# Two-layer transformer with pooling, sliding-window and memory attention, squared MLP

A Trainium2 kernel in Tile, and a series of changes to it. Each change is traced through the code, then its result is given.

The kernel loads 1024 tokens, transposes them into eight `h` tiles and runs two layers. Layer 0 mixes by pooling and layer 1 by sliding-window attention (`swa`), both beside attention over 256 memory rows (`mem_attn`), and each layer ends in an MLP. TensorE multiplies high and low float32r parts in `mm3`, which calls `tick`; `tick` resumes generator tasks, at most two of them attention tiles, and so decides where their instructions stand in the written order. Tile places every semaphore and hands out the slots of each tag, and outside special sections its scheduler may move ready work ahead. At the start `banks` holds eight one-bank tiles live at once, two of them `tr`; since the Trainium skill's page "PSUM — Partial Sum Buffer" gives eight banks per partition, `tr` has exactly two slots.

## The inputs

The reference program's inputs, by name, type and shape:

~~~text
x: float32 [1, 1024, 1024]
mem: float32 [1, 256, 1024]
norm_mix: float32 [2, 1024]
w_in: float32 [2, 1024, 1024]
pool_w: float32 [1, 4, 192, 192]
pool_scale: float32 [1, 768]
kv_norm: float32 [1024]
w_kv: float32 [1024, 512]
k_norm: float32 [64]
q_norm: float32 [1, 64]
sinks: float32 [1, 12]
mem_norm: float32 [2, 1024]
w_mem_kv: float32 [2, 1024, 512]
mem_q_norm: float32 [2, 64]
mem_k_norm: float32 [2, 64]
w_out: float32 [2, 1024, 1024]
norm_mlp: float32 [2, 1024]
w_up: float32 [2, 1024, 4096]
w_down: float32 [2, 4096, 1024]
~~~

## The kernel

This version passes the check below. Parts that the changes do not touch are left out, as marked.

~~~python
from contextlib import ExitStack
from types import SimpleNamespace
import concourse.bass as bass
import concourse.tile as tile
from concourse import mybir
from concourse.masks import make_identity
from concourse._compat import with_exitstack
F32 = mybir.dt.float32
F32R = mybir.dt.float32r
AF = mybir.ActivationFunctionType
ALU = mybir.AluOpType
AX = mybir.AxisListType
PSUM = bass.MemoryType.PSUM
DRAM = bass.MemoryType.DRAM
P = 128
D = 1024
S = 1024
HALF = 512
NK = D // P
NT = S // P
DFF = 4096
FB = 1024
AHEAD = 0
WAHEAD = 2
NFB = DFF // FB
MEMLEN = 256
NH = 12
EPS = 1e-6
GB = 9
NF = 3.5
HB = 1
QB = 2
SB = [3, 4]
YB = [2, 2]
FAR = 3.0e38
# ... lines 36 to 59 left out
):
    nc = tc.nc
    x2, mem2, out2 = x[0], mem[0], out[0]
    def pool(name, bufs, **kw):
        return ctx.enter_context(tc.tile_pool(name=name, bufs=bufs, **kw))
# ... lines 65 to 79 left out
    def open_scope(*pools):
        z.stack = ExitStack()
        for name, bufs in pools:
            setattr(z, name, z.stack.enter_context(tc.tile_pool(name=name, bufs=bufs)))
    def open_mixing(l):
        open_scope(("qsp", 4), ("sp", SB[l]), ("ptp", 4), ("mkp", 1), ("ysp", YB[l]), ("hrp", HB), *([("rbp", 2), ("dp", 1)] if l == 0 else []))
    def open_mlp():
        open_scope(("wap", 4), ("rbp", 2), ("sqp", QB))
    def close_scope():
        z.stack.close()
    open_mixing(0)
    def h_tile(shape=None, dtype=F32):
        return hp.tile(shape or [P, S], dtype, tag="h", name="h")
    def g_tile(shape=None, dtype=F32):
        return gp.tile(shape or [P, S], dtype, tag="g", name="g")
    def x_tile(shape=None, dtype=F32R):
        return xp.tile(shape or [P, 2, HALF], dtype, tag="x", name="x")
    def t_tile(shape=None):
        return tp.tile(shape or [P, HALF], F32, tag="t", name="t")
    def y_tile(shape=None):
        return z.ysp.tile(shape or [P, HALF], F32, tag="ys", name="ys")
    def s_tile(shape):
        return z.sp.tile(shape, F32, tag="s", name="s")
    def mm_tile():
        return mmps.tile([P, HALF], F32, tag="mm", name="mm")
    def tr_tile():
        return trps.tile([P, HALF], F32, tag="tr", name="tr")
    def sps_tile():
        return sps.tile([P, HALF], F32, tag="sps", name="sps")
    def pv_tile():
        return pvps.tile([P, 4, P], F32, tag="pv", name="pv")
    def small(n, tag):
        return sm.tile([P, n], F32, tag=tag, name=tag)
    ident = cst.tile([P, P], F32, name="ident")
    make_identity(nc, ident)
    ones = cst.tile([P, 1], F32, name="ones")
    nc.gpsimd.memset(ones, 1.0)
    ones_row = cst.tile([1, P], F32, name="ones_row")
    nc.gpsimd.memset(ones_row, 1.0)
    blk2 = cst.tile([P, 2], F32, name="blk2")
    nc.gpsimd.memset(blk2, 0.0)
    nc.gpsimd.memset(blk2[0:64, 0:1], 1.0)
    nc.gpsimd.memset(blk2[64:P, 1:2], 1.0)
    mhalf = cst.tile([P, 16], F32, name="mhalf")
    nc.gpsimd.memset(mhalf, -0.5)
    invcnt = cst.tile([P, 4, 16], F32, name="invcnt")
    for wi in range(4):
        w = 2 << wi
        for t in range(w):
            nc.gpsimd.memset(invcnt[:, wi, t:(t + 1) if t < w - 1 else 16], 1.0 / (t + 1))
    dist = cst.tile([P, P], F32, name="dist")
    nc.gpsimd.iota(dist, pattern=[[-1, P]], base=0, channel_multiplier=1, allow_small_or_imprecise_dtypes=True)
    below = t_tile([P, P])
    nc.gpsimd.memset(below, 0.0)
    nc.gpsimd.affine_select(out=below, in_=below, compare_op=ALU.is_ge, fill=float(P), base=0,
                            pattern=[[-1, P]], channel_multiplier=1)
    nc.vector.tensor_tensor(dist, dist, below, op=ALU.add)
    causal = cst.tile([P, 2, P], mybir.dt.uint8, name="causal")
    nc.vector.tensor_scalar(causal, below.rearrange("p (a k) -> p a k", a=1).broadcast_to([P, 2, P]), 0.0, None,
                            op0=ALU.is_equal)
    mix_rows = t_tile()[0:16, 0:P]
    vec_rows = t_tile()[0:52, 0:P]
    sink_row = cst.tile([1, NH], F32, name="sink_row")
    def load_gains():
        nc.scalar.dma_start(out=mix_rows, in_=norm_mix.rearrange("l (k p) -> (l k) p", p=P))
    def load_vectors():
        for r0, ap in ((0, norm_mlp), (24, mem_norm)):
            nc.sync.dma_start(out=vec_rows[r0:r0 + 16, :], in_=ap.rearrange("l (k p) -> (l k) p", p=P))
        nc.sync.dma_start(out=vec_rows[16:24, :], in_=kv_norm.rearrange("(k p) -> k p", p=P))
        nc.sync.dma_start(out=vec_rows[40:46, :], in_=pool_scale.rearrange("l (k p) -> (l k) p", p=P))
        for r0, n, ap in ((46, 1, k_norm.rearrange("(a d) -> a d", a=1)), (47, 1, q_norm), (48, 2, mem_q_norm),
                          (50, 2, mem_k_norm)):
            nc.sync.dma_start(out=vec_rows[r0:r0 + n, :].rearrange("r (e d) -> r e d", e=2),
                              in_=ap.rearrange("r (e d) -> r e d", e=1).broadcast_to([n, 2, 64]))
        nc.sync.dma_start(out=sink_row, in_=sinks)
    active, waiting = [], []
    def spawn(gen, delay=0.0):
        active.append([delay, gen])
    def step(task):
        try:
            task[0] = next(task[1])
            return True
        except StopIteration:
            return False
    def tick(us):
        for task in list(active):
            task[0] -= us
            if task[0] <= 0 and not step(task):
                active.remove(task)
        while waiting and len(active_tiles()) < 2:
            task = [0.0, waiting.pop(0), True]
            active.append(task)
# ... lines 172 to 174 left out
    def launch(tiles, delay):
        def run():
            waiting.extend(tiles)
            return
            yield
        spawn(run(), delay)
    def active_tiles():
        return [t for t in active if len(t) == 3]
    def drain(tiles_too=True):
        while active or (tiles_too and waiting):
            tick(0.65)
    def split(src, dst, gain=None):
        hi, lo = dst[:, 0], dst[:, 1]
        if gain is None:
# ... lines 189 to 193 left out
    def fetch_unit(srcs, nk):
        raw = rawp.tile([P, nk, P], F32, tag="raw", name="raw")
        for cs, ap in srcs:
            nc.sync.dma_start(out=raw[:, :, cs], in_=ap.rearrange("(k p) n -> p k n", p=P))
        return raw
    def load_unit(srcs, nk, gain=None):
        return split_unit(fetch_unit(srcs, nk), nk, gain)
    def split_unit(raw, nk, gain=None):
        parts = []
        for k0 in range(0, nk, 4):
# ... lines 204 to 208 left out
            w = wp.tile([P, 2, 4, P], F32R, tag="w", name="w")
# ... lines 210 to 212 left out
    ALL = slice(0, P)
    def mm3(ps, wsel, asel, ks, us=0.65):
        n = len(ks)
        for i, k in enumerate(ks):
            w0, w1 = wsel(k, 0), wsel(k, 1)
            a0, a1 = asel(k, 0), asel(k, 1)
            nc.tensor.matmul(ps, w0, a0, start=i == 0, stop=False)
            nc.tensor.matmul(ps, w0, a1, start=False, stop=False)
            nc.tensor.matmul(ps, w1, a0, start=False, stop=i == n - 1)
            tick(us)
    def transpose4(dst_ps, srcs):
        for i, s in enumerate(srcs):
            nc.tensor.transpose(dst_ps[:, i * P:(i + 1) * P], s, ident)
    def rows_of(col, j0):
        ps = tr_tile()
        transpose4(ps, [col[:, j0 + j:j0 + j + 1].broadcast_to([P, P]) for j in range(4)])
        return ps
    class Norm:
        def __init__(self, rows=True):
            self.rows = rows
            self.acc, self.last = [None, None], [None, None]
            self.col = sm.tile([P, NT], F32, tag="rstd", name="rstd")
            self.r2 = sm.tile([P, NT], F32, tag="rstd2", name="rstd2")
            self.rowb = [None, None]
        def add(self, hf, src, last, eng=None):
# ... lines 238 to 241 left out
            sq = z.sqp.tile([P, HALF], F32, tag="sq", name="sq")
# ... lines 243 to 245 left out
            else:
                (eng or nc.gpsimd).tensor_tensor(self.acc[hf], self.acc[hf], sq, op=ALU.add)
        def finish(self, hf):
            def run():
                yield NF
                ps = tr_tile()
                for j in range(4):
                    for i, part in enumerate((self.acc[hf], self.last[hf])):
                        nc.tensor.matmul(ps[:, j:j + 1], part[:, j * P:(j + 1) * P], ones, start=i == 0, stop=i == 1)
                yield from self.from_sum(hf, ps[:, 0:4])
            spawn(run())
        def from_sum(self, hf, ss):
            v = small(4, "v4")
            nc.vector.tensor_scalar(v, ss, 1.0 / D, EPS, op0=ALU.mult, op1=ALU.add)
            c = self.col[:, 4 * hf:4 * hf + 4]
            nc.gpsimd.tensor_tensor(c, v, mhalf[:, 0:4], op=ALU.pow)
            r2 = self.r2[:, 4 * hf:4 * hf + 4]
            nc.vector.scalar_tensor_tensor(r2, c, 1.0 / 64, c, op0=ALU.mult, op1=ALU.mult)
            if self.rows:
                yield 2.0
                ps = rows_of(self.col, 4 * hf)
                self.rowb[hf] = z.rbp.tile([P, HALF], F32, tag="rb", name="rb")
                nc.scalar.activation(self.rowb[hf], ps, AF.Copy)
    def hs(hf):
        return slice(hf * HALF, (hf + 1) * HALF)
    hd = [dr.tile([P, S], F32, name=f"hd{n}") for n in range(NK)]
    h = [None] * NK
    xs = [[None] * NK, [None] * NK]
    def xsel(hf):
        return lambda k, s: xs[hf][k][:, s]
    def load_x(nrm, between):
        for n in range(NK):
            h[n] = h_tile()
        xsum = small(NT, "xsum")
        toks = []
        load_gains()
        for t in range(NT):
            xt = g_tile()
            nc.sync.dma_start(out=xt, in_=x2[t * P:(t + 1) * P, :])
            toks.append(xt)
            if t == 1:
                between()
            if t == 7:
                load_vectors()
        def half(hf):
            tk = toks[4 * hf:4 * hf + 4]
            if hf == 0:
                banks = [tr_tile(), tr_tile(), mm_tile(), mm_tile(), mm_tile(), sps_tile(), sps_tile(), pv_tile().rearrange("p a t -> p (a t)")]
                for j in range(4):
                    for n in range(NK):
                        nc.tensor.transpose(banks[n][:, j * P:(j + 1) * P], tk[j][:, n * P:(n + 1) * P], ident)
            for n in range(NK):
                if hf == 0:
# ... lines 299 to 307 left out
                else:
                    nc.vector.tensor_copy(h[n][:, hs(hf)], ps)
                eng = nc.gpsimd if n % 3 == 1 else nc.vector
                eng.tensor_tensor(m[:, 1], h[n][:, hs(hf)], m[:, 0].bitcast(F32), op=ALU.subtract)
                if hf == 1:
                    nc.sync.dma_start(out=hd[n], in_=h[n])
                yield 0.6
        def finish():
            for hf in range(2):
                for j in range(4):
                    t = 4 * hf + j
                    nc.scalar.activation(toks[t], toks[t], AF.Square, accum_out=xsum[:, t:t + 1])
                    yield 1.2
                yield from nrm.from_sum(hf, xsum[:, 4 * hf:4 * hf + 4])
        return half, finish
    memT = []
    def load_mem():
        mtok = []
        for j in range(2):
            mt = g_tile([P, D])
            nc.sync.dma_start(out=mt, in_=mem2[j * P:(j + 1) * P, :])
            mtok.append(mt)
        msum = small(2, "msum")
# ... lines 331 to 345 left out
    memkv_d = dr.tile([P, 1024], F32, name="memkv_d")
    def mem_layer(l, alloc):
        kt = g_tile()
        kv = kt[:, 0:512]
        vt = g_tile()[:, 0:512] if l == 1 else z.mkp.tile([P, 512], F32, tag="mkv", name="mkv")
# ... lines 351 to 357 left out
        def asel(k, s):
            return ms[k // 2][:, s, k % 2, :]
# ... lines 360 to 379 left out
        def v_tail(u, y):
            yield 0.7
            bp = tr_tile()
            for j in range(2):
                nc.tensor.transpose(bp[:, j * P:(j + 1) * P], y[:, j * P:(j + 1) * P], ident)
            dst = vt.rearrange("p (j f) -> p j f", j=2)[:, :, (u - 2) * P:(u - 1) * P]
            nc.vector.tensor_copy(dst, bp[:, 0:MEMLEN].rearrange("p (j f) -> p j f", j=2))
# ... lines 387 to 396 left out
    def stack_keys(src, hi, lo):
        for e in range(2):
            ln = slice(64 * e, 64 * e + 64)
            nc.scalar.activation(hi[e][ln], src[ln], AF.Copy)
            nc.vector.tensor_tensor(lo[e][ln], src[ln], hi[e][ln].bitcast(F32), op=ALU.subtract)
    def clear_other(t):
        for e in range(2):
            nc.gpsimd.memset(t[64 - 64 * e:P - 64 * e, :, e, :].bitcast(F32), 0.0)
    def mem_keys(kv):
        hi = z.mkp.tile([P, 2, 2, MEMLEN], F32R, tag="mkh", name="mkh")
        lo = z.mkp.tile([P, 2, 2, MEMLEN], F32R, tag="mkl", name="mkl")
# ... lines 408 to 414 left out
    def query_stack(key, chunks, n):
        if n % 2 == 0:
            c = slice(n * P, n * P + 2 * P)
            out_ = []
            for q in chunks:
                st = z.qsp.tile([P, 2, 2 * P], F32R, tag="qs", name="qs")
# ... lines 421 to 424 left out
    def scores(ps, st, n, khi, klo):
        t = slice((n % 2) * P, (n % 2 + 1) * P)
        nc.tensor.matmul(ps, st[:, 0, t], khi, start=True, stop=False)
        nc.tensor.matmul(ps, st[:, 0, t], klo, start=False, stop=False)
        nc.tensor.matmul(ps, st[:, 1, t], khi, start=False, stop=True)
    def mem_weights(l, u, raw=None):
        if raw is None:
            raw = fetch_unit([(ALL, w_in[l][:, 768 + u * P:768 + (u + 1) * P])], NK)
        return split_unit(raw, NK, g_mix[l])
    def mem_queries(wsel, u, hf, nrm, rm, q, late=0.0):
        ps = mm_tile()
        mm3(ps, wsel, xsel(hf), range(NK))
        nc.scalar.activation(q[:, hs(hf)], ps, AF.Copy)
        spawn(head_stats(q[:, hs(hf)], hf, nrm, rm[:, 4 * hf:4 * hf + 4, 2 * u:2 * u + 2]), late)
    def begin(gen):
        task = [0.0, gen]
        if step(task):
            active.append(task)
    def head_stats(y, hf, nrm, dst):
# ... lines 444 to 447 left out
        for j in range(4):
            nc.tensor.matmul(st[:, 2 * j:2 * j + 2], sq[:, j * P:(j + 1) * P], blk2, start=True, stop=True)
        sv = st[:, 0:8].rearrange("p (j a) -> p j a", a=2)
        v = sm.tile([P, 4, 2], F32, tag="hv", name="hv")
        r2b = nrm.r2[:, 4 * hf:4 * hf + 4].rearrange("p (j a) -> p j a", a=1).broadcast_to([P, 4, 2])
        rb = nrm.col[:, 4 * hf:4 * hf + 4].rearrange("p (j a) -> p j a", a=1).broadcast_to([P, 4, 2])
        nc.vector.tensor_tensor(v, sv, r2b, op=ALU.mult)
        nc.vector.tensor_scalar(v, v, EPS, None, op0=ALU.add)
        pw = sm.tile([P, 4, 2], F32, tag="hpw", name="hpw")
        nc.gpsimd.tensor_tensor(pw, v, mhalf[:, 0:8].rearrange("p (j a) -> p j a", a=2), op=ALU.pow)
        nc.vector.tensor_tensor(dst, pw, rb, op=ALU.mult)
    def pt_from(i, ps):
        pt = z.ptp.tile([P, ps.shape[1]], F32, tag="pt", name="pt")
        if i % 2:
            nc.scalar.activation(pt[:, 0:ps.shape[1]], ps, AF.Copy)
        else:
            nc.vector.tensor_copy(pt[:, 0:ps.shape[1]], ps)
        return pt
    def mem_attn(key, n, mk, vt, mq, rm, od):
        if n % 2 == 0:
            query_stack(key, mq, n)
            yield 1.27
        qs = query_stack(key, mq, n)
        khi, klo = mk
        sums = small(4, "msums")
        rinv = small(4, "mrinv")
        ss = []
        for j in range(2):
            s = s_tile([P, 2, MEMLEN])
            ss.append(s)
            s_ps = sps.tile([P, 2, 256], F32, tag="sps", name="sps")
            scores(s_ps, qs[j], n, khi[:, j], klo[:, j])
            m = small(2, "mm2")
            nc.vector.tensor_reduce(m, s_ps, axis=AX.X, op=ALU.max)
            nm = small(2, "nm2")
            nc.vector.scalar_tensor_tensor(nm, m, -1.0, rm[:, n, 2 * j:2 * j + 2], op0=ALU.mult, op1=ALU.mult)
            for e in range(2):
                nc.scalar.activation(s[:, e, :], s_ps[:, e, :], AF.Exp, bias=nm[:, e:e + 1],
                                     scale=rm[:, n, 2 * j + e:2 * j + e + 1],
                                     accum_out=sums[:, 2 * j + e:2 * j + e + 1])
            nc.vector.reciprocal(rinv[:, 2 * j:2 * j + 2], sums[:, 2 * j:2 * j + 2])
            nc.vector.tensor_tensor(s, s, rinv[:, 2 * j:2 * j + 2].rearrange("p (e o) -> p e o", o=1)
                                    .broadcast_to([P, 2, MEMLEN]), op=ALU.mult)
        yield 3.61
        pts = {}
        for j in range(2):
            ps = tr_tile()
            transpose4(ps, [ss[j][:, e, b * P:(b + 1) * P] for e in range(2) for b in range(2)])
            for e in range(2):
                pts[e, j] = pt_from(e, ps[:, 2 * e * P:2 * (e + 1) * P])
        yield 0.91
        pv = pv_tile()
        for j in range(2):
            for b in range(2):
                for e in range(2):
                    c0 = b * 256 + (2 * j + e) * 64
                    nc.tensor.matmul(pv[64 * e:64 * e + 64, j, :], vt[:, c0:c0 + 64],
                                     pts[e, j][:, b * P:(b + 1) * P], start=b == 0, stop=b == 1)
        o = z.hrp.tile([P, 3, P], F32, tag="hr", name="hr")
        nc.scalar.activation(o[:, 0:2, :], pv[:, 0:2, :], AF.Copy)
        hf, c = n // 4, slice((n % 4) * P, (n % 4 + 1) * P)
        nc.sync.dma_start(out=od[hf][:, 0:2, c], in_=o[:, 0:2, :])
    def remix(od, i, hf, alloc=t_tile):
        t = alloc([P, HALF])
        nc.sync.dma_start(out=t, in_=od[hf][:, i, :])
        m = x_tile()
        split(t, m)
        return m
    ORDER = (1, 2, 6, 5, 3, 7, 4)
    EARLY, W_AHEAD, LOOK, FULL = 2, 3, 16, 2.5
    LO, SUM2, CPY = 0.605, 1.137, 0.54
    class Weights:
        def __init__(self, w, r0, c0, flip=0):
            self.w, self.r0, self.c0, self.flip = w, r0, c0, flip
            self.a = {}
        def load(self, n, k):
            if (n, k) not in self.a:
                t = self.a[n, k] = z.wap.tile([P, 4, HALF], F32, tag="wa", name="wa")
                r = self.r0 + (k ^ self.flip) * HALF
                nc.sync.dma_start(out=t, in_=self.w[r:r + HALF, self.c0 + n * HALF:self.c0 + (n + 1) * HALF]
                                  .rearrange("(k p) n -> p k n", p=P))
        def at(self, n, k, p):
            self.load(n, k)
            return self.a[n, k][:, :, p * P:(p + 1) * P]
    LOADS = ((0, 0), (0, 1), (1, 0), (1, 1))
    RAW = {1: (0, 0), 2: (0, 1), 4: (1, 1), 5: (1, 0), 6: (0, 0), 7: (0, 0), 3: (0, 1)}
    def split_hi(src, dst):
        nc.scalar.activation(dst[:, 0], src, AF.Copy)
    def split_lo(src, dst):
        nc.vector.tensor_tensor(dst[:, 1], src, dst[:, 0].bitcast(F32), op=ALU.subtract)
    class Piece:
        __slots__ = ("due", "emit", "dve", "act", "pre", "gap", "x", "w", "slot")
        def __init__(self, due, emit, dve=0.0, act=0.0, pre=(), gap=1, x=0, w=0):
            self.due, self.emit, self.dve, self.act, self.pre, self.gap = due, emit, dve, act, pre, gap
            self.x, self.w, self.slot = x, w, None
    x_live, turn = [0], [0]
    WP = 5
    def bank_tile(kind):
        if kind == 0:
            return mm_tile()
        if kind == 1:
            return sps_tile()
        return pv_tile().rearrange("p a t -> p (a t)")
    class Stream:
# ... lines 552 to 562 left out
        def stationary(self):
            turn[0] += 1
            return wp.tile([P, 2, 4, P], F32R, tag="w", name="w") if turn[0] % 5 else g_tile([P, 2, 4, P], F32R)
        def piece(self, *args, **kw):
            p = Piece(*args, **kw)
            self.pieces.append(p)
            return p
        def loads(self, wt, first):
            rel, self.releases = self.releases[:4], self.releases[4:]
            out_ = {}
            for j, nk in enumerate(LOADS):
                pre = [rel[j]] if rel else []
                out_[nk] = self.piece(max(first - 3, 0) if rel else -1, lambda nk=nk: wt.load(*nk), pre=pre)
            return out_
        def next_weights(self, wt, ws):
            n = len(self.units)
            ld = self.loads(wt, n)
            for j in range(2):
                hi, lo, box = self.split_pieces(n - 1 + j, lambda j=j: wt.at(j, 0, 0),
                                                self.stationary, [ld[j, 0]], w=1)
                lo.emit = lambda j=j, box=box, lo=lo.emit: (lo(), ws.update({(j, 0): box[0]}))
        def split_pieces(self, due, src, make, pre, x=0, w=0):
            box = []
            def hi():
                box.append(make())
                split_hi(src(), box[0])
# ... lines 589 to 596 left out
        def add_block(self, wt, b, fin, evac, pairs=range(4), cached=None, store=None, alloc=x_tile, b_in_x=False,
# ... lines 598 to 600 left out
            T = {}
# ... lines 602 to 613 left out
                        def fetch(c=c, step=step, m=m):
                            t = step.win[c] = alloc([P, 2, HALF], F32R)
                            nc.sync.dma_start(out=t.bitcast(F32), in_=cached[m][c])
# ... lines 617 to 627 left out
                        def src(n=n, t=t, kk=kk, i=i, m=m):
                            return (T["t1", kk][0] if m == 5 else b(n, t, kk))[:, i, :]
                        def make(step=step, c=c):
                            step.win[c] = alloc([P, 2, HALF], F32R)
                            return step.win[c]
# ... lines 633 to 686 left out
        def sums(self, m, b, fin, T, wins, first):
            for kk in range(2):
# ... lines 689 to 696 left out
                elif m == 5:
                    box = T["t1", kk] = []
                    def t1(kk=kk, box=box):
                        box.append(rawp.tile([P, 2, HALF], F32, tag="raw", name="raw"))
                        tt(nc.vector, box[0], b(1, 1, kk), b(0, 0, kk), ALU.subtract)
# ... lines 702 to 705 left out
        def freed(self, due, after):
            def emit():
                x_live[0] -= 1
            self.piece(due, emit, pre=after, gap=1)
        def met(self, r):
            if isinstance(r, Piece):
                return r.slot
            if callable(r):
                return -99 if r() else None
            return self.events.get(r)
        def can(self, q):
            return all(self.can(r) if isinstance(r, Piece) and r.slot is None else self.met(r) is not None
                       or isinstance(r, Piece) for r in q.pre)
# ... lines 719 to 728 left out
        def ready(self, q, i):
            return all(self.met(r) is not None and self.met(r) + (q.gap if isinstance(r, Piece) else 1) <= i
                       for r in q.pre)
        def fill(self, i):
            left = []
            for q in self.pieces:
# ... lines 735 to 800 left out
    def tt(eng, out_, a, b, op):
        eng.tensor_tensor(out_, a, b, op=op)
    def accumulate(done, at):
        def evac(st, m, p, ps, slot):
            def acc(n, t, final=False):
                c = h[4 * n + p][:, hs(at(t))]
                nc.vector.tensor_tensor(c, ps, c, op=ALU.add)
                st.load[0] += LO
                if final and done:
                    done(st, 4 * n + p, at(t), slot)
            acc(*{1: (0, 0), 2: (0, 0, True), 6: (1, 0), 5: (1, 1), 3: (0, 1, True), 7: (1, 1, True), 4: (1, 0, True)}[m])
        return evac
    def mlp(l, nrm, gain, wt0, ws, hook, then=None):
        store = {m: [dr.tile([P, 2, HALF], F32, name=f"win{l}_{m}_{c}") for c in range(4)] for m in ORDER}
        st = Stream(w_live=2)
        st.then = then
        def hid_at(hid, n, t, p):
            if hid[n][t][p // 2] is None:
                hid[n][t][p // 2] = g_tile([P, 2, HALF])
            return hid[n][t][p // 2][:, p % 2, :]
        def grid():
            return [[[None] * 2 for _ in range(2)] for _ in range(2)]
# ... lines 823 to 825 left out
            def square():
                nc.scalar.activation(c, c, AF.Square)
                st.load[1] += CPY
                st.events["fin", blk, n, t, p] = st.now
# ... lines 830 to 870 left out
                        def square(r=r, n=n):
                            nc.scalar.activation(r, r, AF.Square)
                            st.events["fin", 0, n, hf, 0] = st.now
# ... lines 874 to 881 left out
            def half_w(n=n):
                ws[n, 1] = split_w(wt0.at(n, 1, 0))
# ... lines 884 to 890 left out
                    def norm(t=t, k2=k2, i=i, k=k):
                        if i == 0:
                            xb[k2 // 2][t][k2 % 2] = x_tile([P, 2, HALF], F32)
                        nc.vector.scalar_tensor_tensor(xb[k2 // 2][t][k2 % 2][:, i, :], h[k][:, hs(t)], gain[:, k:k + 1],
                                                       nrm.rowb[t], op0=ALU.mult, op1=ALU.mult)
# ... lines 896 to 911 left out
    def split_w(src, st=Stream):
        w = st.stationary(None)
        split(src, w)
        return w
    def reload(n):
        h[n] = h_tile()
        nc.sync.dma_start(out=h[n], in_=hd[n])
    def mixed(nrm, gain):
        return lambda st, n, hf, slot: after_mix(n, hf, nrm, gain)
    def after_mix(n, hf, nrm, gain):
        src = h[n][:, hs(hf)]
        xs[hf][n] = x_tile()
        split(src, xs[hf][n], gain[:, n:n + 1])
        nrm.add(hf, src, n == NK - 1)
        if n == NK - 1:
            nrm.finish(hf)
    nrm = Norm()
    first = []
    half_x, finish_x = load_x(nrm, lambda: first.append(fetch_unit([(ALL, w_in[0][:, 768:768 + P])], NK)))
    cols = cst.tile([P, 68], F32, name="cols")
    def to_cols(c0, rows):
        n = rows.shape[0]
        vps = tr_tile()
        nc.tensor.transpose(vps[:, 0:n], rows, ident[0:n, 0:n])
        nc.vector.tensor_copy(cols[:, c0:c0 + n], vps[:, 0:n])
    g_mix = [cols[:, 0:8], cols[:, 8:16]]
    g_mlp = [cols[:, 16:24], cols[:, 24:32]]
# ... lines 939 to 941 left out
    kg = cst.tile([P, 3], F32, name="kg")
    nsink_b = cst.tile([P, NH], F32, name="nsink_b")
    sink_p = cst.tile([P, 2, 6], F32, name="sink_p")
    rm = sm.tile([P, NT, 4], F32, tag="rm", name="rm")
    mq = [h_tile() for _ in range(2)]
    def spread_vectors():
        to_cols(16, vec_rows)
        nc.vector.scalar_tensor_tensor(kg[:, 0:1], cols[:, 62:63], -0.125, cols[:, 63:64], op0=ALU.mult, op1=ALU.mult)
        nc.vector.scalar_tensor_tensor(kg[:, 1:3], cols[:, 64:66], 0.125, cols[:, 66:68], op0=ALU.mult, op1=ALU.mult)
        ps = tr_tile()
        nc.tensor.matmul(ps[:, 0:NH], ones_row, sink_row, start=True, stop=True)
        nc.vector.tensor_scalar(nsink_b, ps[:, 0:NH], -1.0, None, op0=ALU.mult)
        nc.vector.tensor_copy(sink_p.rearrange("p a (i e) -> p a e i", e=2),
                              ps[:, 0:NH].rearrange("p (a e i) -> p a e i", a=2, e=2))
    to_cols(0, mix_rows)
    mqw = [mem_weights(0, 0, first[0])]
    for _ in half_x(0):
        pass
    spawn(half_x(1), 3.0)
    mqw.append(mem_weights(0, 1))
    for hf in range(2):
        for u in range(2):
            mem_queries(mqw[u], u, hf, nrm, rm, mq[u], 14.0)
            if (u, hf) == (1, 0):
                spread_vectors()
        if hf == 0:
            load_mem()
            spawn(finish_x(), 1.0)
    mem1 = mem_layer(1, g_tile)
    memkv, memv = mem_layer(0, g_tile)
    drain(False)
    for i in range(2):
        nc.scalar.dma_start(out=memkv_d[:, i * 512:(i + 1) * 512], in_=mem1[i])
    memk = mem_keys(memkv)
    od_m = [dr.tile([P, 2, HALF], F32, name=f"od_m{hf}") for hf in range(2)]
    launch([mem_attn(0, n, memk, memv, mq, rm, od_m) for n in range(NT)], 2.94)
    mixb = [[[None] * 2 for _ in range(2)] for _ in range(2)]
    def mix_at(c, hf):
        q = mixb[1 - c // 4][1 - hf]
        kk = c % 4 // 2
        if q[kk] is None:
            q[kk] = x_tile([P, 2, HALF], F32)
        return q[kk][:, c % 2, :]
    PARTS = [[(0, P, 0)], [(0, 64, 0), (64, P, 1)], [(0, P, 1)], [(0, P, 2)], [(0, 64, 2), (64, P, 3)], [(0, P, 3)]]
    d_t = [[None] * 6, [None] * 6]
    def main_unit0(c):
        u = h_tile()
        parts = PARTS[c]
        levels = [g_tile() if c > 2 else h_tile() for _ in range(parts[-1][2] + 1)]
        wsel = load_unit([(ALL, w_in[0][:, c * P:(c + 1) * P])], NK, g_mix[0])
        for hf in range(2):
            ps = mm_tile()
            mm3(ps, wsel, xsel(hf), range(NK))
            nc.vector.tensor_tensor(u[:, hs(hf)], ps, nrm.rowb[hf], op=ALU.mult)
            pool_diff(c, hf, u, levels)
    def pool_diff(c, hf, u, levels):
        parts = PARTS[c]
        t0, t1 = hf * HALF, (hf + 1) * HALF
        cur, lo_lane = u, 0
        for lev, nxt in enumerate(levels):
            sh = 1 << lev
            ln = slice(lo_lane, P)
# ... lines 1004 to 1012 left out
        if (c, hf) == (1, 1):
            d = z.dp.tile([P, 2, HALF], F32R, tag="d", name="d")
# ... lines 1015 to 1028 left out
    BLK = {(0, 0): 0, (0, 1): 1, (1, 0): 2, (1, 1): 3, (1, 2): 4, (2, 1): 5, (2, 2): 6}
    def pool_mix_weights(pr):
        raw = h_tile([P, 7, P])
        nc.gpsimd.memset(raw, 0.0)
# ... lines 1033 to 1044 left out
        return raw
    def pool_mix(pr, wsel):
        for oc in (2, 1, 0):
            ics = [i for i in (2, 1, 0) if (i, oc) in BLK]
# ... lines 1049 to 1071 left out
    st.add_block(Weights(w_out[0], 0, 0, 1), lambda n, t, kk: mixb[n][t][kk], lambda n, t, kk: [],
                 accumulate(mixed(nrm, g_mlp[0]), lambda t: 1 - t), alloc=g_tile)
    wt0, ws0 = Weights(w_up[0], 0, 0), {}
    st.next_weights(wt0, ws0)
# ... lines 1076 to 1078 left out
    def last0(st, n, hf, slot):
        st.piece(slot + LOOK - 1, lambda: last0_split(n, hf), dve=1.2, act=1.1, x=1)
    def last0_split(n, hf):
# ... lines 1082 to 1087 left out
        if hf == (1 if n < NK // 2 else 0):
            nc.scalar.dma_start(out=hd[n], in_=h[n])
    mqw, mq_raw = [], []
    def mem_ahead(stage):
        if stage:
            mqw.append(mem_weights(1, 0, mq_raw[0]))
        else:
            mq_raw.append(fetch_unit([(ALL, w_in[1][:, 768:768 + P])], NK))
# ... lines 1096 to 1101 left out
    memkv = t_tile()
    nc.sync.dma_start(out=memkv, in_=memkv_d[:, 0:512])
    memv = z.mkp.tile([P, 512], F32, tag="mkv", name="mkv")
    nc.sync.dma_start(out=memv, in_=memkv_d[:, 512:1024])
    memk = mem_keys(memkv)
    rm = sm.tile([P, NT, 4], F32, tag="rm", name="rm")
    mq = [h_tile() for _ in range(2)]
    mqw.append(mem_weights(1, 1))
    for u in range(2):
        for hf in (1, 0):
            mem_queries(mqw[u], u, hf, nrm, rm, mq[u])
    od_m = [dr.tile([P, 2, HALF], F32, name=f"od_n{hf}") for hf in range(2)]
    launch([mem_attn(1, n, memk, memv, mq, rm, od_m) for n in range(NT)], 3.5)
    bias, spare = [], []
    def build_bias(after):
        for heads in (range(0, 8), range(8, NH)):
            t = g_tile([P, 8, P])
            spare[:] = [t[:, 4:8, :]]
            for i, head in enumerate(heads):
                slope = 2.0 ** (-8.0 * (head + 1) / NH)
                ins = nc.gpsimd.tensor_scalar(t[:, i, :], dist, slope, 1.0, op0=ALU.mult, op1=ALU.mult)
                tc.add_manual_dep(
                    ins.ins, after.ins.name,
                    mybir.DependencyInfo(mybir.DependencyClass.Sync, mybir.DependencyReason.DATA),
                    reason="late")
                bias.append(t[:, i, :])
    def head_unit(weights, gain, kgain, dst):
        wsel = load_unit(weights, NK, gain)
        last = []
        def tail(hf, ps):
            y = y_tile()
            last.append(nc.scalar.activation(y, ps, AF.Copy))
            r = sm.tile([P, 4, 2], F32, tag="hr8", name="hr8")
            yield from head_stats(y, hf, nrm, r)
            rb = t_tile([P, 8, 64])
            nc.vector.tensor_copy(rb, r.rearrange("p j (a o) -> p (j a) o", o=1).broadcast_to([P, 8, 64]))
            yield 3.12
            bp = tr_tile()
            transpose4(bp, [rb[:, 2 * j:2 * j + 2, :].rearrange("p a o -> p (a o)") for j in range(4)])
            if kgain is None:
                nc.vector.tensor_tensor(dst[:, hs(hf)], y, bp, op=ALU.mult)
            else:
                nc.vector.scalar_tensor_tensor(y, y, kgain, bp, op0=ALU.mult, op1=ALU.mult)
                yk = y.rearrange("p (b k) -> p b k", k=P)
                stack_keys(yk, [dst[hf][:, :, e, :] for e in range(2)], [dst[2 + hf][:, :, e, :] for e in range(2)])
        for hf in range(2):
            ps = mm_tile()
            mm3(ps, wsel, xsel(hf), range(NK))
            begin(tail(hf, ps))
        return last[-1]
    def v_unit(pr, dst):
        wsel = load_unit([(ALL, w_kv[:, 256 + pr * P:256 + (pr + 1) * P])], NK, g_kv)
        dv = dst.rearrange("p (t f) -> p t f", f=P)
        def tail(hf, ps):
            y = y_tile()
# ... lines 1157 to 1168 left out
    kh, vh, qh = [None] * 2, [None] * 2, [None] * 6
    def k_unit(pr, alloc):
        kh[pr] = [(alloc if i < 3 else g_tile)([P, 4, 2, P], F32R) for i in range(4)]
        for t in kh[pr]:
            clear_other(t)
        return head_unit([(ALL, w_kv[:, pr * P:(pr + 1) * P])], g_kv, kg[:, 0:1], kh[pr])
    def q_unit(ci, alloc):
        pr, i = divmod(ci, 3)
        qh[ci] = alloc()
        ha, hb = 6 * pr + i, 6 * pr + 3 + i
        head_unit([(slice(0, 64), w_in[1][:, ha * 64:ha * 64 + 64]),
                   (slice(64, P), w_in[1][:, hb * 64:hb * 64 + 64])], g_mix[1], None, qh[ci])
    def vv_unit(pr, alloc):
        vh[pr] = alloc()
        v_unit(pr, vh[pr])
    def swa(n, pr, put):
        chunks = qh[3 * pr:3 * pr + 3]
        if n % 2 == 0:
            query_stack(2 + pr, chunks, n)
            yield 1.61
        qs = query_stack(2 + pr, chunks, n)
        nb = 1 if n == 0 else 2
        nms, sums = small(6, "snm"), small(6, "ssum")
        s = s_tile([P, 6, P])
        for i in range(3):
            s_ps = sps.tile([P, 2, 2, P], F32, tag="sps", name="sps")
            sg = s[:, 2 * i:2 * i + 2, :]
            first_, last_ = max(n - 1, 0), n
            if first_ // 4 == last_ // 4:
                kb = slice(first_ % 4, last_ % 4 + 1)
                scores(s_ps[:, 2 - nb:, :, :], qs[i], n, kh[pr][n // 4][:, kb], kh[pr][2 + n // 4][:, kb])
            else:
                for b, k in ((0, first_), (1, last_)):
                    scores(s_ps[:, b, :, :], qs[i], n, kh[pr][k // 4][:, k % 4], kh[pr][2 + k // 4][:, k % 4])
            if nb == 2:
                nc.scalar.activation(sg, s_ps[:, 0], AF.Copy)
            else:
                nc.gpsimd.memset(sg, FAR)
            nc.vector.copy_predicated(sg, causal, s_ps[:, 1])
            for e in range(2):
                t, hd_ = 2 * i + e, 6 * pr + 3 * e + i
                nc.vector.tensor_tensor_reduce(s[:, t, :], s[:, t, :], bias[hd_], 1.0,
                                               nsink_b[:, hd_:hd_ + 1], ALU.add, ALU.min, nms[:, t:t + 1])
                nc.scalar.activation(s[:, t, :], s[:, t, :], AF.Exp, bias=nms[:, t:t + 1], scale=-1.0,
                                     accum_out=sums[:, t:t + 1])
            if i == 1:
                yield 1.9
        es = small(6, "ses")
        nc.vector.tensor_tensor(es, nms, sink_p[:, pr, :], op=ALU.add)
        nc.scalar.activation(es, es, AF.Exp)
        nc.vector.tensor_tensor(es, es, sums, op=ALU.add)
        rinv = small(6, "srinv")
        nc.vector.reciprocal(rinv, es)
        nc.vector.tensor_tensor(s, s, rinv.rearrange("p (t o) -> p t o", o=1).broadcast_to([P, 6, P]), op=ALU.mult)
        yield 5.0
        pts = {}
        for e in range(2):
            ps = tr_tile()
            transpose4(ps, [s[:, 2 * i + e, :] for i in range(3)])
            pt = pt_from(1, ps[:, 0:3 * P])
            pts[e, 0] = pt
            if nb == 2:
                own = z.ptp.tile([P, 3 * P], F32, tag="pt", name="pt")
                pts[e, 1] = own
                nc.gpsimd.affine_select(
                    out=own.rearrange("p (i q) -> p i q", q=P), in_=pt.rearrange("p (i q) -> p i q", q=P),
                    compare_op=ALU.is_ge, fill=0.0, base=0, pattern=[[0, 3], [1, P]], channel_multiplier=-1)
        v = [vh[pr][:, (n - nb + 1) * P:(n - nb + 2) * P]]
        if nb == 2:
            v.append(spare[0][:, 2 * (n % 2) + pr, :])
            nc.vector.tensor_tensor(v[1], vh[pr][:, n * P:(n + 1) * P], v[0], op=ALU.subtract)
        yield 3.2
        pv = pv_tile()
        pvf = pv[:, 0:3, :].rearrange("p a t -> p (a t)")
        for b in range(nb):
            for e in range(2):
                nc.tensor.matmul(pvf[64 * e:64 * e + 64, :], v[b][:, 64 * e:64 * e + 64], pts[e, b][:, 0:3 * P],
                                 start=b == 0, stop=b == nb - 1)
        put(n, pv)
    gate = k_unit(0, h_tile)
    build_bias(gate)
    vv_unit(0, h_tile)
    for ci in range(3):
        q_unit(ci, h_tile if ci < 2 else g_tile)
    od_s = [dr.tile([P, 3, HALF], F32, name=f"od_s{hf}") for hf in range(2)]
    done_lo = []
    def put_lo(n, pv):
        done_lo.append(n)
        o = z.hrp.tile([P, 3, P], F32, tag="hr", name="hr")
        nc.scalar.activation(o, pv[:, 0:3, :], AF.Copy)
        hf, c = n // 4, slice((n % 4) * P, (n % 4 + 1) * P)
        nc.sync.dma_start(out=od_s[hf][:, :, c], in_=o)
    launch([swa(n, 0, put_lo) for n in range(NT)], 7.2)
    vv_unit(1, g_tile)
    for ci in range(3, 6):
        q_unit(ci, g_tile)
    k_unit(1, h_tile)
    mix = [[None] * NK, [None] * NK]
# ... lines 1267 to 1269 left out
    def put_hi(n, pv):
        hf, c = n // 4, slice((n % 4) * P, (n % 4 + 1) * P)
        for j in range(3):
            split(pv[:, j, :], mix[hf][3 + j][:, :, c])
    waiting.extend(swa(n, 1, put_hi) for n in range(NT))
    while len(done_lo) < NT:
        tick(0.65)
    for hf in range(2):
        for j in range(2):
            mix[hf][6 + j] = remix(od_m, j, hf)
        for j in range(3):
            mix[hf][j] = remix(od_s, j, hf)
    def out_rows(pr, n):
        return [(slice(64 * e, 64 * e + 64),
                 w_out[1][384 * pr + 192 * e:384 * pr + 192 * e + 192, n * P:(n + 1) * P]
                 .rearrange("(i l) n -> l i n", l=64)) for e in range(2)]
    for n in range(NK):
        raw = rawp.tile([P, 5, P], F32, tag="raw", name="raw")
        for ln, ap in out_rows(0, n):
            nc.sync.dma_start(out=raw[ln, 0:3, :], in_=ap)
        nc.sync.dma_start(out=raw[:, 3:5, :], in_=w_out[1][768:1024, n * P:(n + 1) * P].rearrange("(k p) n -> p k n", p=P))
        wsel = split_unit(raw, 5)
        reload(n)
        for hf in range(2):
            ps = mm_tile()
            mm3(ps, wsel, lambda k, s: mix[hf][k if k < 3 else k + 3][:, s], (3, 4, 0, 1, 2))
            nc.vector.tensor_tensor(h[n][:, hs(hf)], ps, h[n][:, hs(hf)], op=ALU.add)
    drain()
    close_scope()
    open_mlp()
    nrm = Norm()
    wt1, ws1 = Weights(w_up[1], 0, 0), {}
    for nk in LOADS:
        wt1.load(*nk)
    for n in range(NK):
        raw = rawp.tile([P, 3, P], F32, tag="raw", name="raw")
        for ln, ap in out_rows(1, n):
            nc.sync.dma_start(out=raw[ln], in_=ap)
        wsel = split_unit(raw, 3)
        for hf in range(2):
            ps = mm_tile()
# ... lines 1311 to 1313 left out
    def last1(st, n, hf, slot):
        def run():
# ... lines 1316 to 1319 left out
            nc.scalar.activation(o, ps, AF.Copy)
            nc.sync.dma_start(out=out2[hf * HALF:(hf + 1) * HALF, n * P:(n + 1) * P].rearrange("(j p) f -> p j f", p=P),
                              in_=o.rearrange("p (j f) -> p j f", f=P))
        spawn(run())
# ... lines 1324 to 1327 left out
_INS = ["x", "mem", "norm_mix", "w_in", "pool_w", "pool_scale", "kv_norm", "w_kv", "k_norm", "q_norm", "sinks",
        "mem_norm", "w_mem_kv", "mem_q_norm", "mem_k_norm", "w_out", "norm_mlp", "w_up", "w_down"]
def kernel(**inputs):
# ... lines 1331 to 1335 left out
    for name in _INS:
        a = np.ascontiguousarray(np.asarray(inputs[name]))
        arrays[f"in_{name}"] = a
        args.append(nc.dram_tensor(f"in_{name}", a.shape, mybir.dt.from_np(a.dtype), kind="ExternalInput").ap())
    o = nc.dram_tensor("out_0", (1, S, D), F32, kind="ExternalOutput").ap()
# ... lines 1341 to 1345 left out
~~~

## The check

Each version is built for the chip and then run in the instruction-level simulator with its race detector on. The run must end, and the outputs must be finite and agree with the reference within bounds. A version can fail by a data race (a PSUM bank conflict among them), a semaphore race, a deadlock, NaN or inf, wrong values, a read of memory that it has not written, or a refusal by the build. The simulator fills memory that was never written with NaN and refuses most reads of bytes that still belong to an earlier tile. Tile gives a tile its slot at its first write; tiles of one tag take their slots in the order in which the code first writes them, while other ready work may be reordered; a deadlock over slots is found when the kernel is built.

## Change 1, to the kernel above

~~~diff
--- before.py
+++ after.py
@@ -141,7 +141,7 @@
     vec_rows = t_tile()[0:52, 0:P]
     sink_row = cst.tile([1, NH], F32, name="sink_row")
     def load_gains():
-        nc.scalar.dma_start(out=mix_rows, in_=norm_mix.rearrange("l (k p) -> (l k) p", p=P))
+        nc.sync.dma_start(out=mix_rows, in_=norm_mix.rearrange("l (k p) -> (l k) p", p=P))
     def load_vectors():
         for r0, ap in ((0, norm_mlp), (24, mem_norm)):
             nc.sync.dma_start(out=vec_rows[r0:r0 + 16, :], in_=ap.rearrange("l (k p) -> (l k) p", p=P))
@@ -283,7 +283,7 @@
             xt = g_tile()
             nc.sync.dma_start(out=xt, in_=x2[t * P:(t + 1) * P, :])
             toks.append(xt)
-            if t == 1:
+            if t == 3:
                 between()
             if t == 7:
                 load_vectors()
@@ -486,8 +486,9 @@
                                      scale=rm[:, n, 2 * j + e:2 * j + e + 1],
                                      accum_out=sums[:, 2 * j + e:2 * j + e + 1])
             nc.vector.reciprocal(rinv[:, 2 * j:2 * j + 2], sums[:, 2 * j:2 * j + 2])
-            nc.vector.tensor_tensor(s, s, rinv[:, 2 * j:2 * j + 2].rearrange("p (e o) -> p e o", o=1)
-                                    .broadcast_to([P, 2, MEMLEN]), op=ALU.mult)
+            for e in range(2):
+                i = 2 * j + e
+                nc.gpsimd.tensor_scalar(s[:, e, :], s[:, e, :], rinv[:, i:i + 1], 1.0, op0=ALU.mult, op1=ALU.mult)
         yield 3.61
         pts = {}
         for j in range(2):
@@ -953,10 +954,12 @@
         nc.vector.tensor_scalar(nsink_b, ps[:, 0:NH], -1.0, None, op0=ALU.mult)
         nc.vector.tensor_copy(sink_p.rearrange("p a (i e) -> p a e i", e=2),
                               ps[:, 0:NH].rearrange("p (a e i) -> p a e i", a=2, e=2))
-    to_cols(0, mix_rows)
-    mqw = [mem_weights(0, 0, first[0])]
-    for _ in half_x(0):
-        pass
+    mqw = []
+    for n, _ in enumerate(half_x(0)):
+        if n == 1:
+            to_cols(0, mix_rows)
+        if n == 3:
+            mqw.append(mem_weights(0, 0, first[0]))
     spawn(half_x(1), 3.0)
     mqw.append(mem_weights(0, 1))
     for hf in range(2):
@@ -1112,11 +1115,10 @@
             mem_queries(mqw[u], u, hf, nrm, rm, mq[u])
     od_m = [dr.tile([P, 2, HALF], F32, name=f"od_n{hf}") for hf in range(2)]
     launch([mem_attn(1, n, memk, memv, mq, rm, od_m) for n in range(NT)], 3.5)
-    bias, spare = [], []
+    bias = []
     def build_bias(after):
         for heads in (range(0, 8), range(8, NH)):
-            t = g_tile([P, 8, P])
-            spare[:] = [t[:, 4:8, :]]
+            t = g_tile([P, len(heads), P])
             for i, head in enumerate(heads):
                 slope = 2.0 ** (-8.0 * (head + 1) / NH)
                 ins = nc.gpsimd.tensor_scalar(t[:, i, :], dist, slope, 1.0, op0=ALU.mult, op1=ALU.mult)
@@ -1226,23 +1228,22 @@
             ps = tr_tile()
             transpose4(ps, [s[:, 2 * i + e, :] for i in range(3)])
             pt = pt_from(1, ps[:, 0:3 * P])
-            pts[e, 0] = pt
+            pts[e, nb - 1] = pt
             if nb == 2:
-                own = z.ptp.tile([P, 3 * P], F32, tag="pt", name="pt")
-                pts[e, 1] = own
-                nc.gpsimd.affine_select(
-                    out=own.rearrange("p (i q) -> p i q", q=P), in_=pt.rearrange("p (i q) -> p i q", q=P),
-                    compare_op=ALU.is_ge, fill=0.0, base=0, pattern=[[0, 3], [1, P]], channel_multiplier=-1)
-        v = [vh[pr][:, (n - nb + 1) * P:(n - nb + 2) * P]]
-        if nb == 2:
-            v.append(spare[0][:, 2 * (n % 2) + pr, :])
-            nc.vector.tensor_tensor(v[1], vh[pr][:, n * P:(n + 1) * P], v[0], op=ALU.subtract)
+                prev = z.ptp.tile([P, 3 * P], F32, tag="pt", name="pt")
+                pts[e, 0] = prev
+                for dst, base, sgn in ((prev, -1, 1), (pt, 0, -1)):
+                    nc.gpsimd.affine_select(
+                        out=dst.rearrange("p (i q) -> p i q", q=P), in_=pt.rearrange("p (i q) -> p i q", q=P),
+                        compare_op=ALU.is_ge, fill=0.0, base=base, pattern=[[0, 3], [-sgn, P]],
+                        channel_multiplier=sgn)
         yield 3.2
         pv = pv_tile()
         pvf = pv[:, 0:3, :].rearrange("p a t -> p (a t)")
         for b in range(nb):
             for e in range(2):
-                nc.tensor.matmul(pvf[64 * e:64 * e + 64, :], v[b][:, 64 * e:64 * e + 64], pts[e, b][:, 0:3 * P],
+                c0 = (n - nb + 1 + b) * P + 64 * e
+                nc.tensor.matmul(pvf[64 * e:64 * e + 64, :], vh[pr][:, c0:c0 + 64], pts[e, b][:, 0:3 * P],
                                  start=b == 0, stop=b == nb - 1)
         put(n, pv)
     gate = k_unit(0, h_tile)
~~~

The change moves the `mix_rows` load to the sync queue and `between()` later, interleaves `to_cols` and `mem_weights` with `half_x(0)`, normalises memory scores on GpSimd, and masks `prev` and `pt` separately against plain `vh`. Two things are to be checked: whether `prev` and `pt` together hold each probability once, beside its own value block, and whether `to_cols` obtains a `tr` slot that `half_x(0)` has released.

In `swa`, `copy_predicated` puts the own-block score where key k ≤ query q, and the previous block's score stays elsewhere, so `pt` holds 128 keys of two blocks. With `nb == 2`, `(prev, -1, 1)` keeps k - q - 1 ≥ 0, and `(pt, 0, -1)` keeps q - k ≥ 0. The first select reads `pt` before the second overwrites it in place, and Tile keeps that order. The conditions are complementary. `c0` pairs b = 0, `prev`, with block n - 1 and b = 1, `pt`, with block n. For n = 0, `nb` is 1 and `pts[e, 0]` is `pt` beside block 0. Every probability is used once.

`banks[0]` and `banks[1]` hold both `tr` slots. Pass n of `half_x(0)` brings bank n into `h[n]` and ends at `yield 0.6`. The body with `n == 1` runs after the second yield, so the readers of both slots stand in front of `vps`, whose own reader follows at once. `mem_weights` at `n == 3` comes after `cols[:, 0:16]` is written, and `first[0]` was filled inside `load_x`.

Verdict: it passes the check.

Result: the version passed the check.

## Change 2, to the kernel above

~~~diff
--- before.py
+++ after.py
@@ -486,8 +486,9 @@
                                      scale=rm[:, n, 2 * j + e:2 * j + e + 1],
                                      accum_out=sums[:, 2 * j + e:2 * j + e + 1])
             nc.vector.reciprocal(rinv[:, 2 * j:2 * j + 2], sums[:, 2 * j:2 * j + 2])
-            nc.vector.tensor_tensor(s, s, rinv[:, 2 * j:2 * j + 2].rearrange("p (e o) -> p e o", o=1)
-                                    .broadcast_to([P, 2, MEMLEN]), op=ALU.mult)
+            for e in range(2):
+                i = 2 * j + e
+                nc.gpsimd.tensor_scalar(s[:, e, :], s[:, e, :], rinv[:, i:i + 1], 1.0, op0=ALU.mult, op1=ALU.mult)
         yield 3.61
         pts = {}
         for j in range(2):
@@ -953,10 +954,12 @@
         nc.vector.tensor_scalar(nsink_b, ps[:, 0:NH], -1.0, None, op0=ALU.mult)
         nc.vector.tensor_copy(sink_p.rearrange("p a (i e) -> p a e i", e=2),
                               ps[:, 0:NH].rearrange("p (a e i) -> p a e i", a=2, e=2))
-    to_cols(0, mix_rows)
-    mqw = [mem_weights(0, 0, first[0])]
-    for _ in half_x(0):
-        pass
+    mqw = []
+    for n, _ in enumerate(half_x(0)):
+        if n == 1:
+            to_cols(0, mix_rows)
+        if n == 3:
+            mqw.append(mem_weights(0, 0, first[0]))
     spawn(half_x(1), 3.0)
     mqw.append(mem_weights(0, 1))
     for hf in range(2):
~~~

The change normalises the memory scores `s` with two GpSimd `tensor_scalar` calls instead of one Vector multiply, and runs `to_cols` and the first `mem_weights` inside the `half_x(0)` loop. Two things are to be checked: whether each half of `s` is scaled by its own `rinv` column before `transpose4` reads it, and whether `to_cols` gets a free `tr` slot and fills `cols` before `mem_weights` uses `g_mix[0]`.

For each j, the `Exp` of half e writes `s[:, e, :]` and writes its row sum into column `2 * j + e` of `sums`. `reciprocal` turns columns 2j and 2j + 1 into the same columns of `rinv`. The new loop takes `i = 2 * j + e` and multiplies `s[:, e, :]` by `rinv[:, i:i + 1]`, then by 1.0. The two calls cover both halves once. `s` and `rinv` lie in SBUF, which GpSimd reaches. `transpose4` reads the same bytes of `ss[j]` after `yield 3.61`, and Tile orders that read behind both writes.

`banks[0]` and `banks[1]` occupy the two `tr` slots. Pass n of `half_x(0)` brings bank n into `h[n]` and then yields, so at `n == 1` passes 0 and 1 are written and `vps` takes a slot whose readers stand earlier. `to_cols(0, mix_rows)` copies 16 columns into `cols[:, 0:16]`. `mem_weights` runs at `n == 3`, two passes later, with `g_mix[0]`, which is `cols[:, 0:8]`. The raw weights `first[0]` were fetched at `t == 1` inside `load_x`.

Verdict: it passes the check.

Result: the version passed the check.

## Change 3, on top of change 1

~~~diff
--- before.py
+++ after.py
@@ -1246,6 +1246,8 @@
                 nc.tensor.matmul(pvf[64 * e:64 * e + 64, :], vh[pr][:, c0:c0 + 64], pts[e, b][:, 0:3 * P],
                                  start=b == 0, stop=b == nb - 1)
         put(n, pv)
+    manual = tc.manual_schedule()
+    manual.__enter__()
     gate = k_unit(0, h_tile)
     build_bias(gate)
     vv_unit(0, h_tile)
@@ -1296,6 +1298,7 @@
             mm3(ps, wsel, lambda k, s: mix[hf][k if k < 3 else k + 3][:, s], (3, 4, 0, 1, 2))
             nc.vector.tensor_tensor(h[n][:, hs(hf)], ps, h[n][:, hs(hf)], op=ALU.add)
     drain()
+    manual.__exit__(None, None, None)
     close_scope()
     open_mlp()
     nrm = Norm()
~~~

The change encloses the code from `k_unit(0, h_tile)` to the `drain()` after the output projection in `tc.manual_schedule()`. Two things are to be checked: whether every tile first written there, including those of `k_unit(1, h_tile)` and `reload(n)`, takes a slot whose last reader stands earlier in the written order, and whether the dependency of `build_bias` on `gate` agrees with that order.

`launch([mem_attn(1, ...` stands before the section with a delay of 3.5, six ticks of 0.65. Its first two tiles are thus written inside `k_unit(0, h_tile)`, whose two `mm3` calls give 16 ticks. Each tile writes four `pt` tiles, all that `("ptp", 4)` has; after `yield 0.91`, two ticks later, come their readers, the `pv` matmuls.

`tick` runs tiles 0 and 1 together. Tile 0 spends two ticks at `yield 1.27`, which tile 1 skips; both spend six at `yield 3.61`. Counted from tile 0's start, tile 0 writes its `pt` at tick 8. Tile 1 writes its four at tick 6, or 7 if it starts a tick later, and its matmuls at tick 8, behind tile 0 in `active`, or at 9.

The section keeps the written order on each engine. Tiles 4 and 5 repeat the pattern: tile 4's `tensor_copy` in `pt_from` needs a slot; tile 5 holds all four; they are freed by tile 5's matmuls, which stand on TensorE behind the first matmuls of `q_unit(0, ...)`, and these need weights split on ScalarE and VectorE behind that copy. The circle closes before `k_unit(1, h_tile)` or `reload(n)`. `gate` is written before `build_bias`, so that dependency agrees.

Verdict: it deadlocks.

Result: the version deadlocked.

~~~text
DeadlockException: Deadlock detected!
Tile pt_8668 (needed by I-8669, InstTensorCopy from kernel.py::464) is waiting for a slot of tag 'pt' (without tag= or offset=, a tile's tag is its name) of pool 'ptp' (bufs=4); all of that tag's slots are held by pt_8647, pt_8649, pt_8656, pt_8658.
If the tiles on a line above must be live at the same time, raise bufs= for their tag or give some of them another tag.
  line 1345, in kernel: with tile.TileContext(nc) as tc:
~~~

## Change 4, on top of change 1

~~~diff
--- before.py
+++ after.py
@@ -954,12 +954,10 @@
         nc.vector.tensor_scalar(nsink_b, ps[:, 0:NH], -1.0, None, op0=ALU.mult)
         nc.vector.tensor_copy(sink_p.rearrange("p a (i e) -> p a e i", e=2),
                               ps[:, 0:NH].rearrange("p (a e i) -> p a e i", a=2, e=2))
-    mqw = []
-    for n, _ in enumerate(half_x(0)):
-        if n == 1:
-            to_cols(0, mix_rows)
-        if n == 3:
-            mqw.append(mem_weights(0, 0, first[0]))
+    to_cols(0, mix_rows)
+    mqw = [mem_weights(0, 0, first[0])]
+    for _ in half_x(0):
+        pass
     spawn(half_x(1), 3.0)
     mqw.append(mem_weights(0, 1))
     for hf in range(2):
~~~

The change moves `to_cols(0, mix_rows)` and the first `mem_weights` call back ahead of the `half_x(0)` loop, which then runs with an empty body. Two things are to be checked: whether the `tr` slot used by `to_cols` can be released before `banks` in `half_x(0)` needs it, and whether `cols` and `first[0]` are both filled before `mem_weights` reads them.

`to_cols` takes one `tr` tile, `vps`, which has one writer, the transpose of `mix_rows`, and one reader, the `tensor_copy` into `cols[:, c0:c0 + n]`. Both stand before the first transpose of `half_x(0)`. `banks` then asks for two `tr` tiles out of two slots: `banks[0]` takes the free one and `banks[1]` the one of `vps`. The release of `vps` needs only that copy, which needs the transpose, `ident` and the `mix_rows` load issued by `load_gains()` at the start of `load_x`. Nothing in that chain reads a bank, so no circle forms.

`to_cols(0, mix_rows)` has 16 rows and fills columns 0 to 15; `g_mix[0]` is `cols[:, 0:8]`, and `mem_weights` is called on the next line. `first[0]` is appended by `between()` at `t == 3`, inside the loop of `load_x` that has ended before this point, and its tile is filled by the DMAs of `fetch_unit`. Tile makes `split_unit` wait for both writers. `mqw` still receives unit 0 first and unit 1 by `append`, as `mqw[u]` expects.

Verdict: it passes the check.

Result: the version passed the check.

## Change 5, to the kernel above

~~~diff
--- before.py
+++ after.py
@@ -1242,9 +1242,12 @@
         pvf = pv[:, 0:3, :].rearrange("p a t -> p (a t)")
         for b in range(nb):
             for e in range(2):
-                nc.tensor.matmul(pvf[64 * e:64 * e + 64, :], v[b][:, 64 * e:64 * e + 64], pts[e, b][:, 0:3 * P],
+                c0 = (n - nb + 1 + b) * P + 64 * e
+                nc.tensor.matmul(pvf[64 * e:64 * e + 64, :], vh[pr][:, c0:c0 + 64], pts[e, b][:, 0:3 * P],
                                  start=b == 0, stop=b == nb - 1)
         put(n, pv)
+    manual = tc.manual_schedule()
+    manual.__enter__()
     gate = k_unit(0, h_tile)
     build_bias(gate)
     vv_unit(0, h_tile)
@@ -1295,6 +1298,7 @@
             mm3(ps, wsel, lambda k, s: mix[hf][k if k < 3 else k + 3][:, s], (3, 4, 0, 1, 2))
             nc.vector.tensor_tensor(h[n][:, hs(hf)], ps, h[n][:, hs(hf)], op=ALU.add)
     drain()
+    manual.__exit__(None, None, None)
     close_scope()
     open_mlp()
     nrm = Norm()
~~~

The change makes the value matmuls in `swa` read `vh[pr]` directly instead of `v`, and encloses the code from `k_unit(0, h_tile)` to `drain()` in `tc.manual_schedule()`. Two things are to be checked: whether every slot taken in that section has its earlier readers written before it, and whether `pts[e, 0]` and `pts[e, 1]` each hold only probabilities belonging to the block of `vh[pr]` they multiply.

`open_mixing` gives `("ptp", 4)`. The `mem_attn` tiles, launched just before the section with delay 3.5, begin after six of the 16 ticks in `k_unit(0, h_tile)`. A tile writes four `pt` tiles, and after `yield 0.91`, two ticks of 0.65, the `pv` matmuls that read them. Of tiles 0 and 1, which run together, only tile 0 pays two ticks for `yield 1.27`; `yield 3.61` costs each tile six. So, counted from tile 0's start, tile 1 writes its `pt` tiles at tick 6, or at 7 when started one tick later. Tile 0 follows at tick 8, and tile 1's matmuls come behind it, at 8 or 9.

Tiles 4 and 5 repeat this: in written order, which the section keeps on each engine, tile 4's `tensor_copy` needs a fifth slot of four. Only tile 5's matmuls free one, and on TensorE they stand behind the first matmuls of `q_unit(0, ...)`, whose weights are split on ScalarE and VectorE behind that copy. Neither tile 4's copy nor tile 5's matmuls can go first.

`pts[e, 0] = pt` carries all 128 probabilities of a query, own-block ones included, and multiplies block n - 1 as before, while `own` now multiplies block n instead of the difference in `v[1]`. Own-block probabilities are thus counted twice for n ≥ 1. That second fault needs a run; the slot circle already stops the build.

Verdict: it deadlocks.

Result: the version deadlocked.

~~~text
DeadlockException: Deadlock detected!
Tile pt_8640 (needed by I-8641, InstTensorCopy from kernel.py::464) is waiting for a slot of tag 'pt' (without tag= or offset=, a tile's tag is its name) of pool 'ptp' (bufs=4); all of that tag's slots are held by pt_8619, pt_8621, pt_8628, pt_8630.
If the tiles on a line above must be live at the same time, raise bufs= for their tag or give some of them another tag.
  line 1345, in kernel: with tile.TileContext(nc) as tc:
~~~

## Change 6, on top of change 2

~~~diff
--- before.py
+++ after.py
@@ -283,7 +283,7 @@
             xt = g_tile()
             nc.sync.dma_start(out=xt, in_=x2[t * P:(t + 1) * P, :])
             toks.append(xt)
-            if t == 1:
+            if t == 3:
                 between()
             if t == 7:
                 load_vectors()
@@ -486,9 +486,8 @@
                                      scale=rm[:, n, 2 * j + e:2 * j + e + 1],
                                      accum_out=sums[:, 2 * j + e:2 * j + e + 1])
             nc.vector.reciprocal(rinv[:, 2 * j:2 * j + 2], sums[:, 2 * j:2 * j + 2])
-            for e in range(2):
-                i = 2 * j + e
-                nc.gpsimd.tensor_scalar(s[:, e, :], s[:, e, :], rinv[:, i:i + 1], 1.0, op0=ALU.mult, op1=ALU.mult)
+            nc.vector.tensor_tensor(s, s, rinv[:, 2 * j:2 * j + 2].rearrange("p (e o) -> p e o", o=1)
+                                    .broadcast_to([P, 2, MEMLEN]), op=ALU.mult)
         yield 3.61
         pts = {}
         for j in range(2):
@@ -1245,7 +1244,8 @@
         pvf = pv[:, 0:3, :].rearrange("p a t -> p (a t)")
         for b in range(nb):
             for e in range(2):
-                nc.tensor.matmul(pvf[64 * e:64 * e + 64, :], v[b][:, 64 * e:64 * e + 64], pts[e, b][:, 0:3 * P],
+                c0 = (n - nb + 1 + b) * P + 64 * e
+                nc.tensor.matmul(pvf[64 * e:64 * e + 64, :], vh[pr][:, c0:c0 + 64], pts[e, b][:, 0:3 * P],
                                  start=b == 0, stop=b == nb - 1)
         put(n, pv)
     gate = k_unit(0, h_tile)
~~~

The change calls `between()` after the fourth token load, returns the normalisation of `s` to one Vector multiply, and makes the value matmuls in `swa` read `vh[pr]` instead of `v`. Two things are to be checked: whether each `pts[e, b]` holds only probabilities belonging to the block of `vh[pr]` it multiplies, and whether the broadcast `rinv` slice matches the layout of `s`.

`copy_predicated` merges two blocks into one [P, P] score tile: own-block keys where k ≤ q, previous-block keys where k > q. `pts[e, 0] = pt` keeps all 128 of them, and `own` keeps those with q - k ≥ 0. The version it starts from multiplies `pt` by V(n-1) and `own` by `v[1]`, which is V(n) - V(n-1), so the own-block part of the first product cancels. Now `c0` gives V(n-1) for b = 0 and V(n) for b = 1, and the difference in `v[1]` is no longer read. The sum is `pt`·V(n-1) + `own`·V(n): a query q carries an extra q + 1 own-block probabilities times the wrong rows. At q = 127 every weight acts twice.

Only n = 0, with `nb` 1, escapes; seven of eight blocks are wrong in all twelve heads, and `w_out[1]` carries them into `h`. The `rinv` slice becomes [P, 2, 1] and then [P, 2, 256], so half e meets column 2j + e, which is right. `first[0]` is still filled before `load_x` returns. The output values are wrong.

Verdict: it gives wrong values.

Result: the version gave wrong values.

~~~text
output 0 (1, 1024, 1024): relative error 2.563e-01 (under 2e-2 is asked for); farthest at (0, 617, 207): -29.085311889648438 for 3.7714881896972656
~~~
